# A change to a kernel

A Trainium2 kernel in raw Bass. Each change is traced through the code before it is run; then its result is given, and at the end why.

## The inputs

From the reference program:

~~~python
D_MODEL = 1024
BATCH = 1
SEQ = 256
DEPTH = 2
DEC_BATCH = 8
DEC_SEQ = 4
PAST_LEN = 2048
PAGE_SIZE = 128
N_BRANCH = 4
BRANCH_WIDTH = D_MODEL // N_BRANCH
EPS = 1e-6
GLA_HEADS = 4
GLA_HEAD_K = BRANCH_WIDTH // GLA_HEADS // 2
GLA_HEAD_V = BRANCH_WIDTH // GLA_HEADS
GLA_GATE_RANK = 16
GLA_GATE_TAU = 16.0
GLA_CHUNK = 32
MLA_HEADS = 4
MLA_NOPE_DIM = 64
MLA_ROPE_DIM = 32
MLA_V_DIM = BRANCH_WIDTH // MLA_HEADS
MLA_Q_LORA = 256
MLA_KV_LORA = 128
ROPE_THETA = 10000.0
Q_BLOCK = 128
RWKV_HEADS = 4
RWKV_HEAD = BRANCH_WIDTH // RWKV_HEADS
RWKV_DECAY_LORA = 64
RWKV_A_LORA = 64
RWKV_GATE_LORA = 128
RWKV_LN_EPS = 64e-5
MLSTM_HEADS = 4
MLSTM_HEAD_QK = BRANCH_WIDTH // MLSTM_HEADS
MLSTM_HEAD_V = BRANCH_WIDTH // MLSTM_HEADS
MLSTM_CHUNK = 64
MEM_LEN = 256
CA_HEADS = 4
CA_HEAD_DIM = D_MODEL // CA_HEADS
D_FF = 2816
CONV_W = 3
GLA_SIZES = (GLA_HEADS * GLA_HEAD_K, GLA_HEADS * GLA_HEAD_K, GLA_HEADS * GLA_HEAD_V, GLA_GATE_RANK, GLA_HEADS * GLA_HEAD_V)
~~~

The reference program's inputs, by name, type and shape:

~~~text
x_prompt: float32 [1, 256, 1024]
x_sample: float32 [8, 4, 1024]
mem_prompt: float32 [1, 256, 1024]
cache_ckv: float32 [2, 160, 128, 128]
cache_kpe: float32 [2, 160, 128, 32]
page_table: int32 [8, 16]
cache_mem_k: float32 [2, 8, 256, 4, 256]
cache_mem_v: float32 [2, 8, 256, 4, 256]
state_gla: float32 [2, 8, 4, 32, 64]
state_rwkv: float32 [2, 8, 4, 64, 64]
state_rwkv_shift: float32 [2, 8, 1024]
state_mlstm_c: float32 [2, 8, 4, 64, 64]
state_mlstm_n: float32 [2, 8, 4, 64]
state_mlstm_m: float32 [2, 8, 4]
state_conv: float32 [2, 8, 2, 2816]
norm_pre_mix: float32 [2, 1024]
norm_post_mix: float32 [2, 1024]
norm_pre_ca: float32 [2, 1024]
norm_post_ca: float32 [2, 1024]
norm_pre_ffn: float32 [2, 1024]
norm_post_ffn: float32 [2, 1024]
w_in: float32 [2, 1024, 7352]
gla_w_gate2: float32 [2, 16, 128]
gla_b_gate: float32 [2, 128]
gla_norm: float32 [2, 64]
mla_norm_q: float32 [2, 256]
mla_norm_kv: float32 [2, 128]
mla_w_uq: float32 [2, 256, 384]
mla_w_uk: float32 [2, 4, 128, 64]
mla_w_uv: float32 [2, 4, 128, 64]
rwkv_mu: float32 [2, 1024]
rwkv_w0: float32 [2, 256]
rwkv_w2: float32 [2, 64, 256]
rwkv_a0: float32 [2, 256]
rwkv_a2: float32 [2, 64, 256]
rwkv_g2: float32 [2, 128, 256]
rwkv_k_k: float32 [2, 256]
rwkv_k_a: float32 [2, 256]
rwkv_r_k: float32 [2, 4, 64]
rwkv_ln_w: float32 [2, 256]
rwkv_ln_b: float32 [2, 256]
mlstm_i_bias: float32 [2, 4]
mlstm_f_bias: float32 [2, 4]
mlstm_norm: float32 [2, 256]
w_branch: float32 [2, 4, 256, 1024]
w_out: float32 [2, 1024, 1024]
ca_norm_mem: float32 [2, 1024]
ca_w_q: float32 [2, 1024, 1024]
ca_w_k: float32 [2, 1024, 1024]
ca_w_v: float32 [2, 1024, 1024]
ca_w_o: float32 [2, 1024, 1024]
ffn_w_up: float32 [2, 1024, 5632]
ffn_conv_w: float32 [2, 3, 2816]
ffn_conv_b: float32 [2, 2816]
ffn_w_down: float32 [2, 2816, 1024]
~~~

## The kernel

This version passes the check below. Parts that the changes do not touch are left out, as marked.

~~~python
from contextlib import ExitStack
import numpy as np
import concourse.bass as bass
from concourse import mybir
F32 = mybir.dt.float32
I32 = mybir.dt.int32
ALU = mybir.AluOpType
ACT = mybir.ActivationFunctionType
AX = mybir.AxisListType
P = 128
D = 1024
KD = D // P
L = 2
TP, NB, TS = 256, 8, 4
# ... lines 15 to 21 stand in the diff
KF = FF // P
MEM = 256
CH = 64
NCH = TP // CH
# ... lines 26 to 30 left out
SCALE_MLA = 96.0 ** -0.5
SCALE_CA = 256.0 ** -0.5
GQ, GK, GR, CQ, CKV, MIX1, MIX2, MQ, MK, MO, RW = 0, 1, 2, 4, 6, 7, 8, 9, 11, 13, 15
# ... lines 34 to 36 left out
for _name, _n in (("pre_mix", 8), ("post_mix", 8), ("pre_ca", 8), ("post_ca", 8), ("pre_ffn", 8), ("post_ffn", 8),
# ... lines 38 to 56 left out
SLOT = 16
RING = 5
ROW = 160
GEMM_BANKS = 4
def plan():
    tiles, at = [], 0
    def add(stage, index, n, reader, hold=False):
        nonlocal at
        tiles.append((stage, index, at, n, reader))
        if not hold:
            at += n
# ... lines 68 to 76 left out
    for j in range(KD):
        add("mem_k", j, KD, "act")
    for half in range(2):
        add("mem_v", (half, 0), 4 * KD, "act", hold=True)
        add("mem_v", (half, 1), 4 * KD, "act")
    for stage in ("out", "ca_q", "ca_o"):
        for j in range(KD):
            add(stage, j, KD, "act")
    for j in range(KF):
        add("ffn_a", j, KD, "act")
        add("ffn_g", j, KD, "dve")
    for j in range(KD):
        add("down", j, KF, "act")
    return tiles, at
MEM_SQUARES_AT, MEM_SUMS_AT = (2, 3), (3, 3)
TILES, NBLOCK = plan()
NSLOT = -(-NBLOCK // SLOT)
READER = [t[4] for t in TILES]
# ... lines 95 to 100 stand in the diff
                not any(u[2] < end and u[2] + u[3] > s * SLOT for u in TILES[g + 1:]))
STAGES = {
    "norm_squares": ("pre_mix_sq", "mem_sq", "post_mix_sq", "pre_ca_sq", "post_ca_sq", "pre_ffn_sq", "post_ffn_sq"),
    "norm_sums": ("pre_mix_ss", "mem_ss", "post_mix_ss", "pre_ca_ss", "post_ca_ss", "pre_ffn_ss", "post_ffn_ss"),
# ... lines 105 to 125 left out
def program(nc, t_in, t_out):
    with ExitStack() as ctx:
# ... lines 128 to 135 left out
        def at(name, n=1):
            return S(name), n + PLACE.get(name, 0)
        ring = sb("weight_ring", [P, RING, SLOT * P])
# ... lines 139 to 142 left out
        X = sb("x_residual", [P, KD, N])
        H = sb("h_normed", [P, KD, N])
        O = sb("o_branches", [P, KD, N])
        SQ = sb("squares", [P, KD, N])
# ... lines 147 to 149 left out
        RS = sb("rstd", [P, N])[:, :]
        r_hs = sb("rwkv_last_rows", [P, 8, NB])
# ... lines 152 to 154 left out
        ps = ctx.enter_context(nc.psum_tensor("banks", [P, 8, 512], F32))
        def carve(word, *shape):
            n = int(np.prod(shape))
            assert word + n <= WORK, (word, n)
            a = work[:, word:word + n]
            if len(shape) == 2:
                a = a.rearrange("p (a b) -> p a b", a=shape[0])
            elif len(shape) == 3:
                a = a.rearrange("p (a b c) -> p a b c", a=shape[0], b=shape[1])
            return a, word + n
        def C(name, n=None, rows=P, r0=0):
            n = {"ident": P, "ones": P}.get(name, 1) if n is None else n
            return con[r0:r0 + rows, CON[name]:CON[name] + n]
        def V(name, j=0, rows=P):
            return vec[0:rows, VEC[name] + j:VEC[name] + j + 1]
        def M(name, a, b, r0=0, r1=P):
            return mat[r0:r1, MAT[name] + a:MAT[name] + b]
# ... lines 172 to 180 stand in the diff
        g_t3, w0 = carve(w0, N)
        g_cum, w0 = carve(w0, N)
        g_eb, w0 = carve(w0, N)
        g_enb, w0 = carve(w0, N)
        g_ebe, w0 = carve(w0, N)
        g_q, w0 = carve(w0, N)
        g_k, w0 = carve(w0, N)
        g_ke, w0 = carve(w0, N)
        g_ktok, w0 = carve(w0, 3, P)
        g_att, w0 = carve(w0, 3, 512)
        sqf = SQ[:, :, :].rearrange("p a b -> p (a b)")
        g_vb = sqf[:, 0:4 * NB * 64].rearrange("p (h n) -> p h n", h=4)
        g_st, w0 = carve(w0, NCH + 1, 64)
        g_ra, w0 = carve(w0, 2, N)
        g_s0, w0 = carve(w0, NB, 64)
        g_s1, _ = carve(g0, NB, 64)
        m_cqn, w0 = carve(g0, 2, N)
        m_qn, w0 = carve(w0, 2, N)
        m_rr, w0 = carve(w0, 2, N)
        m_ta, w0 = carve(w0, N)
        m_tb, w0 = carve(w0, N)
        m_kt, _ = carve(g0, 4, 512)
        m_ck, w0 = carve(w0, N)
        m_cktok, w0 = carve(w0, 3, P)
        m_kp, w0 = carve(w0, N)
        m_qp, w0 = carve(w0, N)
        m_ql, w0 = carve(w0, 4, N)
# ... lines 208 to 221 stand in the diff
        m_po = sqf[:, 1152:1152 + NS]
        m_pot = sqf[0:NS, 1280:1280 + P]
        m_os = sqf[0:64, 1408:1408 + P]
        m_row = sqf[0:1, 1536:1536 + P]
        m_tops = sqf[0:1, 1664:1664 + NS]
        m_sums = sqf[:, 1700:1702]
        m_recs = sqf[0:64, 1702:1703]
        m_krt = sqf[:, 1792:2304]
        m_kr = [O[:, :, :].rearrange("p a b -> p (a b)")[:, 4 * N + i * 512:4 * N + (i + 1) * 512] for i in range(2)]
        prf = PR[:, :, :].rearrange("p a b -> p (a b)")
        l_x, l_t = O[:, 2, :], O[:, 3, :]
# ... lines 233 to 238 left out
        l_g, w0 = carve(m_end, N)
        l_mo, w0 = carve(w0, 1 + NB)
        l_m0, w0 = carve(w0, NB)
        assert L_WORK + 8500 <= m_end
        w0 = L_WORK
        l_gw, w0 = carve(w0, 24)
        l_kw, w0 = carve(w0, 3, 256)
        l_w, w0 = carve(w0, 4, 416)
        l_vb, w0 = carve(w0, 4, NB * 64)
        l_c0, w0 = carve(w0, 2, NB * 64)
        l_n0, w0 = carve(w0, 2, NB)
        l_nbc, w0 = carve(w0, 2, NB, 64)
        l_so, w0 = carve(w0, 2, NB)
        l_qw, w0 = carve(w0, 2, NS)
        l_den, w0 = carve(w0, 2, N)
        l_h, w0 = carve(w0, 2, N)
        l_r, w0 = carve(w0, 2, N)
        l_cp, w0 = carve(w0, 2, 64)
        l_np, w0 = carve(w0, 2)
        r_tw, w0 = carve(0, N)
        r_sg, w0 = carve(w0, N)
        r_s, w0 = carve(w0, 2, N)
        r_a, w0 = carve(w0, 2, N)
        r_g, w0 = carve(w0, 2, N)
        r_kk, w0 = carve(w0, 2, N)
        r_t, w0 = carve(w0, 2, N)
        r_cs, w0 = carve(w0, 2, N)
        r_csx, w0 = carve(w0, 2, N)
        r_cse, w0 = carve(w0, 2, N)
        r_rk, w0 = carve(w0, 2, N)
        r_al, w0 = carve(w0, 2, N)
        r_be, w0 = carve(w0, 2, N)
        r_ka, w0 = carve(w0, 2, N)
        r_rh, w0 = carve(w0, 2, N)
        r_bo, w0 = carve(w0, 2, N)
        r_d = work[:, w0 - 5 * 2 * N:w0 - 5 * 2 * N + 8 * (EXT - 1)].rearrange("p (a b) -> p a b", a=8)
        r_tok, w0 = carve(w0, 4, 256)
        r_at, w0 = carve(w0, 4, P)
        r_tm, w0 = carve(w0, 4, P)
        r_tt, w0 = carve(w0, 4, P)
        r_x, w0 = carve(w0, 4, P)
        r_off, w0 = carve(w0, 4, P)
        r_bt, w0 = carve(w0, 4, P)
        r_rb, w0 = carve(w0, 4, P)
        r_rkm, w0 = carve(w0, 4, P)
        r_bv, w0 = carve(w0, 256)
        r_gt, w0 = carve(w0, 2, P)
        r_u, w0 = carve(w0, 256)
        r_st, w0 = carve(w0, 2, 64)
        r_s0, w0 = carve(w0, 2, NB * 64)
        r_ub = prf[:, 0:2048].rearrange("p (h n) -> p h n", h=4)
        r_vb = prf[:, 2048:4096].rearrange("p (h n) -> p h n", h=4)
        r_sh, w0 = carve(w0, 8, 1 + NB)
        r_tok2, w0 = carve(w0, 4, 256)
        r_bv2, w0 = carve(w0, 256)
        r_gt2, w0 = carve(w0, 2, P)
# ... lines 295 to 301 left out
        c_mem, w0 = carve(0, KD, MEM)
        c_mkt, w0 = carve(w0, KD, MEM)
        c_mv, w0 = carve(w0, 2, D)
        c_rs = c_mv[:, 0, 0:MEM]
        c_kv = []
        for i in range(4):
            a, w0 = carve(w0, 2 * D)
            c_kv.append(a)
        c_pts, w0 = carve(w0, NB, 2, P)
        c_mx, w0 = carve(w0, 8)
# ... lines 312 to 319 stand in the diff
        f_a, w0 = carve(w0, 2, EXC)
        f_c, w0 = carve(w0, 2, EXC - 2)
        f_s, w0 = carve(w0, KF, 2 * NB)
        f_o, w0 = carve(w0, KF, 2 * (1 + NB))
# ... lines 324 to 333 left out
        def bc(ap, shape):
            return ap.broadcast_to(shape)
# ... lines 336 to 348 left out
        def dma(eng, name, dst, src):
            dq[name] = dq.get(name, 0) + 16
            eng.dma_start(dst, src).then_inc(S(name), 16)
        with nc.Block() as block:
            @block.sync
            def _(sp):
                sp.dma_start(con[:, :], t_in["const"]).then_inc(S("load_once"), 16)
                sp.dma_start(X[:, :, :], t_in["x"]).then_inc(S("load_once"), 16)
                sp.dma_start(pages[:, :], t_in["pages"]).then_inc(S("load_once"), 16)
                sp.wait_ge(*at("load_once", 48))
        with nc.Fori(0, L) as layer:
            def dram(name, group=t_in):
                a = group[name][bass.ds(layer, 1)]
                k = len(a.shape)
                if k == 3:
                    return a.rearrange("o p a -> (o p) a")
                if k == 4:
                    return a.rearrange("o p a b -> (o p) a b")
                return a.rearrange("o p a b c -> (o p) a b c")
            def dram_out(name):
                return dram(name, t_out)
            with nc.Block() as block:
                @block.sync
                def _(sp):
                    def slot(s):
                        if s >= RING:
                            sp.wait_ge(*at("gemm_done", slot_done(s - RING)))
                        src = t_in["w"][bass.ds(layer, 1), s].rearrange("o p a -> (o p) a")
                        sp.dma_start(ring[:, s % RING, :], src).then_inc(S(f"slot_full{s % RING}"), 16)
                    def cache(b):
                        at_b = [sp.value_load(pages[0:1, b * PAGES + p:b * PAGES + p + 1], min_val=0, max_val=POOL - 1)
                                for p in range(PAGES)]
                        if b >= KV_SLOTS:
                            sp.wait_ge(*at("mla_pv", b - KV_SLOTS + 1))
# ... lines 383 to 404 stand in the diff
                    dma(pool, "stores", dram_out("gla_p"), g_st[:, NCH, :])
                    dma(pool, "stores", dram_out("gla_s"), g_s1[:, :, :])
                    pool.wait_ge(*at("mla_norm"))
                    dma(pool, "stores", dram_out("ckv"), m_ck[:, :])
                    dma(pool, "stores", dram_out("kpe"), m_kp[0:32, :])
                    pool.wait_ge(*at("mla_done"))
                    pool.wait_ge(*at("stores", 64))
                    dma(pool, "load_ml", l_c0[:, :, :], dram("ml_c"))
                    dma(pool, "load_ml", l_n0[:, :, :], dram("ml_n"))
                    pool.wait_ge(*at("ml_state"))
                    dma(pool, "stores_ml", dram_out("ml_c_s"), l_c0[:, :, :])
                    dma(pool, "stores_ml", dram_out("ml_n_s"), l_n0[:, :, :])
                    dma(pool, "stores_ml", dram_out("ml_c_p"), l_cp[:, :, :])
                    dma(pool, "stores_ml", dram_out("ml_n_p"), l_np[:, :])
                    dma(pool, "stores_ml", dram_out("ml_m_ps"), l_mo[0:4, :])
# ... lines 420 to 445 left out
                def _(pe):
                    mm = nc.tensor.matmul
                    def add(out, lhs, rhs):
                        return mm(out, lhs, rhs, start=False, stop=True, skip_group_check=True)
                    def put(out, lhs, rhs):
                        return mm(out, lhs, rhs, start=True, stop=True, skip_group_check=True)
                    def turn(out, in_):
                        k = in_.shape[0]
                        return nc.tensor.transpose(out, in_, ident[0:k, 0:k])
                    fences = [0]
                    def fence(ins):
                        fences[0] += 1
                        ins.then_inc(S("rows_free"), 1)
                        pe.wait_ge(*at("rows_free", fences[0]))
# ... lines 460 to 462 left out
                    def gemm(g, rhs, lhs=None, width=N, normed=None):
                        stage, _, first, n, _ = TILES[g]
# ... lines 465 to 468 left out
                        if lhs is None:
                            for k in range(n):
                                slot_here(first + k)
                                if normed:
                                    pe.wait_ge(*at(normed + "_done", k + 1))
# ... lines 474 to 481 left out
                        last.then_inc(S("gemm_done"), 1)
                    def slot_here(i):
                        s = i // SLOT
                        if s >= arrived[0]:
                            pe.wait_ge(*at(f"slot_full{s % RING}", 16 * (s // RING + 1)))
# ... lines 487 to 560 left out
                    mm(ps[:, 2, 0:N], C("ones"), SQ[:, 3, :], start=False, stop=True)
                    put(ps[:, 3, 0:N], C("ones"), SQ[:, 4, :]).then_inc(S("mla_ss"), 1)
                    pe.wait_ge(*at("mla_norm"))
                    for j in range(4):
                        for k in range(2):
                            last = mm(ps[:, 2 + j, 0:N], M("uq", k * 512 + j * P, k * 512 + (j + 1) * P), m_cqn[:, k, :],
                                      start=k == 0, stop=k == 1)
                    pe.wait_ge(*at("gla_done"))
                    for i, (c0, n) in enumerate(TT):
                        last = turn(ps[0:n, 6, i * P:(i + 1) * P], m_ck[:, c0:c0 + n])
# ... lines 571 to 573 left out
                        hb, hp = 64 * (h % 2), h // 2
                        last = put(ps[:, h, 0:N], M("uk", hp * P, (hp + 1) * P, hb, hb + 64), m_qn[hb:hb + 64, hp, :])
                    last.then_inc(S("mla_ql"), 1)
                    pe.wait_ge(*at("mla_qlc"))
                    for qt in range(2):
                        nk = (qt + 1) * P
# ... lines 580 to 595 stand in the diff
                                          start=b == 0, stop=b == qt)
                        last.then_inc(S("mla_ol"), 1)
                    pe.wait_ge(*at("mla_qs"))
                    def q_rows(b, k):
                        c = 64 * b + 48 - 16 * k
                        return m_qz[:, c:c + 64]
                    for b in range(NB):
                        out = ps[64 * (b % 2):64 * (b % 2) + 64, 7, NS * (b // 2):NS * (b // 2) + NS]
                        mm(out, q_rows(b, 0), m_ck[:, TP:N], start=b < 2, stop=False, skip_group_check=True)
                        add(out, m_qpz[0:32, 64 * b:64 * b + 64], m_kp[0:32, TP:N])
                    add(ps[:, 7, 0:P], ident, C("bias_own", P)).then_inc(S("mla_own"), 1)
# ... lines 607 to 624 left out
                    def maxima(g):
                        pe.wait_ge(*at("mla_top", g + 1))
                        turn(ps[0:1, 7, 0:P], m_top[:, g:g + 1]).then_inc(S("mla_topt"), 1)
                    def maxima_back(g):
                        pe.wait_ge(*at("mla_max_s", g + 1))
                        turn(ps[:, 7, P:P + 1], m_row).then_inc(S("mla_maxt"), 1)
                    def attend(g):
# ... lines 632 to 634 left out
                        turn(ps[0:NS, 7, 2 * P:3 * P], m_po).then_inc(S("mla_pt_s"), 1)
# ... lines 636 to 638 left out
                        for b in (2 * g, 2 * g + 1):
# ... lines 640 to 645 left out
                            last.then_inc(S("mla_pv"), 1)
                    def outputs(g):
                        pe.wait_ge(*at("mla_os", g + 1))
                        turn(ps[:, 7, 0:64], m_os).then_inc(S("mla_ot"), 1)
# ... lines 650 to 692 left out
                    for h in range(4):
                        if h >= 2:
                            pe.wait_ge(*at("ml_w", h - 1))
                        bias, qk = ps[:, 4 + h % 2, :], ps[:, 6 + h % 2, :]
# ... lines 697 to 885 left out
                    gates = tiles_of("gate", "up")
# ... lines 887 to 891 left out
                    for g, t in gates[1:]:
                        if t == ("up", (0, 2)) + t[2:]:
                            pe.wait_ge(*at("rw_done"))
                        if t[0] == "gate":
                            gemm(g, lambda k: H[:, k, :])
                        else:
                            gemm(g, lambda k: O[:, 2 * t[1][1] + k, :])
                            if t[1] == MEM_SUMS_AT:
                                sum_squares("mem", sq=c_mkt)
                    for g, t in tiles_of("mem_k"):
                        gemm(g, lambda k: c_mem[:, k, :], width=MEM, normed="mem" if t[1] == 0 else None)
                    for g, t in tiles_of("mem_v"):
                        tok = t[1][1]
                        gemm(g, None, lhs=lambda k: c_mem[:, k, tok * P:(tok + 1) * P])
                    pe.wait_ge(*at("mixed", KD))
                    projection("out", lambda k: PR[:, k, :], "post_mix")
                    sum_squares("pre_ca")
                    for g, t in tiles_of("ca_q"):
                        gemm(g, lambda k: H[:, k, :], normed="pre_ca" if t[1] == 0 else None)
                    read_done(pe, "ca_q")
                    for qt in range(2):
# ... lines 913 to 926 stand in the diff
                                for b in range(2):
                                    last = mm(ps[:, 6 + d // 4, d % 4 * P:(d % 4 + 1) * P], c_mv[:, b, d * P:(d + 1) * P],
                                              c_pt[:, b, h, :], start=b == 0, stop=b == 1)
                        last.then_inc(S("ca_o"), 1)
                    pe.wait_ge(*at("ca_oc", 2))
                    def mem_scores(g):
                        for b in (2 * g, 2 * g + 1):
                            pe.wait_ge(*at(f"ca_full{b % 4}", 16 * (b // 4 + 1)))
                            k_t = c_kv[b % 4].rearrange("p (a s) -> p a s", a=KD)
                            for h in range(4):
                                for j in range(2):
                                    last = mm(ps[32 * h:32 * h + 32, g, b % 2 * MEM:(b % 2 + 1) * MEM], O[:, 2 * h + j, TP:N],
# ... lines 939 to 975 left out
                def _(act):
# ... lines 977 to 980 left out
                    def wait(name, n=1):
                        act.wait_ge(*at(name, n))
                    def tile_ready(g):
                        wait("gemm_done", g + 1)
                    def rms(name, rs=RS):
                        wait(name + "_ss")
                        step(A(rs, ps[:, 7, 0:rs.shape[1]], ACT.Sqrt, bias=eps, scale=1.0 / D), name + "_rstd")
                    def squares(name, src, gained, sq=SQ, after=None):
                        for k in range(KD):
                            if after:
                                wait(after, k + 1)
                            step(A(sq[:, k, :], src[:, k, :], ACT.Square), name + "_sq")
                            step(A(gained[:, k, :], src[:, k, :], ACT.Identity, scale=V(name, k)))
                    def into(stage, dst, name=None):
                        for g, t in tiles_of(stage):
                            tile_ready(g)
                            src = ps[:, g % GEMM_BANKS, 0:N]
                            if name:
                                step(A(SQ[:, t[1], :], src, ACT.Square), name + "_sq")
# ... lines 1000 to 1013 stand in the diff
                            f = ACT.Silu if j in (GR, GR + 1) else ACT.Sigmoid if j in (MO, MO + 1) else ACT.Copy
                            step(A(PR[:, j, :], src[:, 0:N], f), "bank_read_act")
                    wait("gla_abs")
                    step(A(g_t3, g_t2, ACT.Exp))
                    step(A(g_t3, g_t3, ACT.Ln, bias=one), "gla_log")
                    for g, t in tiles_of("in_tok"):
                        if t[1] == 1:
                            wait("gla_cum")
                            step(A(g_eb, g_cum, ACT.Exp, scale=1.0 / 16))
                            step(A(g_enb, g_cum, ACT.Exp, scale=-1.0 / 16))
                            step(A(g_ebe, g_t2, ACT.Exp, scale=1.0 / 16), "gla_exp")
# ... lines 1025 to 1028 left out
                    step(A(SQ[:, 0:2, :], ps[:, 6:8, 0:N], ACT.Square), "gla_sq")
                    step(A(SQ[:, 2:5, :], PR[:, CQ:CQ + 3, :], ACT.Square), "mla_sq")
                    wait("gla_ss")
                    step(A(g_ra, ps[:, 0:2, 0:N], ACT.Ln, bias=eps, scale=1.0 / 64))
                    step(A(g_ra, g_ra, ACT.Exp, scale=-0.5), "gla_r")
                    wait("mla_ss")
                    step(A(m_rr[:, 0, :], ps[:, 2, 0:N], ACT.Ln, bias=eps, scale=1.0 / 256))
                    step(A(m_rr[:, 1, :], ps[:, 3, 0:N], ACT.Ln, bias=eps, scale=1.0 / 128))
                    step(A(m_rr, m_rr, ACT.Exp, scale=-0.5), "mla_r")
                    wait("mla_ql")
                    copy(m_ql, ps[:, 0:4, 0:N], "mla_qlc")
                    for qt in range(2):
# ... lines 1041 to 1048 stand in the diff
                                 "mla_ptc" if b == qt else None)
                        wait("mla_ol", qt + 1)
                        copy(m_ol[:, :, qt * P:(qt + 1) * P], ps[:, 6, :].rearrange("p (h t) -> p h t", h=4), "mla_olc")
                    def exps(g):
                        wait("mla_nm", g + 1)
                        step(A(m_ps, ps[:, g, :], ACT.Exp, bias=m_top[:, g:g + 1], scale=SCALE_MLA, accum_out=m_sums[:, 0:1]))
                        step(A(m_po, m_own[:, NS * g:NS * g + NS], ACT.Exp, bias=m_top[:, g:g + 1], scale=SCALE_MLA,
                               accum_out=m_sums[:, 1:2]), "mla_p_s")
                    wait("ml_abs")
                    step(A(l_t[0:4, :], l_t[0:4, :], ACT.Exp))
                    step(A(l_t[0:4, :], l_t[0:4, :], ACT.Ln, bias=one[0:4, :]), "ml_log")
                    for b in range(NB):
                        if b == 3:
                            wait("ml_rows")
                            step(A(l_rows[0:4, :], l_rows[0:4, :], ACT.Exp), "ml_exp")
# ... lines 1064 to 1141 left out
                    for g, t in tiles_of("gate"):
# ... lines 1143 to 1147 left out
                        if (d, n) == MEM_SQUARES_AT:
                            wait("load_mem", 16)
                            squares("mem", c_mem, c_mem, c_mkt)
                        if (d, n) == MEM_SUMS_AT:
                            rms("mem", c_rs)
                    for g, t in tiles_of("mem_k"):
                        tile_ready(g)
                        copy(c_mkt[:, t[1], :], ps[:, g % GEMM_BANKS, 0:MEM], "bank_read_act")
                    for g, t in tiles_of("mem_v"):
# ... lines 1157 to 1159 left out
                    into("out", O, "post_mix")
                    rms("post_mix")
                    squares("pre_ca", X, H, after="post_mix_done")
                    rms("pre_ca")
                    into("ca_q", O)
# ... lines 1165 to 1172 stand in the diff
                        copy(H[:, :, qt * P:(qt + 1) * P].rearrange("p (a d) t -> p a d t", a=2),
                             ps[:, 6:8, :].rearrange("p a (d t) -> p a d t", d=4), "ca_oc")
                    for g in range(NB // 2):
                        wait("ca_max_s", g + 1)
                        for b in (2 * g, 2 * g + 1):
                            step(A(c_ps[:, b, :], ps[:, g, b % 2 * MEM:(b % 2 + 1) * MEM], ACT.Exp, bias=c_nm[:, b:b + 1],
                                   scale=SCALE_CA, accum_out=c_sum[:, b:b + 1]), "ca_p_s" if b % 2 else None)
# ... lines 1180 to 1182 left out
                    copy(H[:, :, TP:N].rearrange("p (h j) t -> p j h t", j=2),
                         ps[:, 1, 0:256].rearrange("p (j h t) -> p j h t", j=2, h=4), "ca_oc_s")
                    into("ca_o", O, "post_ca")
                    rms("post_ca")
                    squares("pre_ffn", X, H, after="post_ca_done")
# ... lines 1188 to 1205 left out
                def _(dve):
                    step = Steps(dve, "dve_step")
                    v = nc.vector
                    def wait(name, n=1):
                        dve.wait_ge(*at(name, n))
                    def tt(out, a, b, op, signal=None):
                        step(v.tensor_tensor(out, a, b, op), signal)
                    def ts(out, a, s1, s2, op0, op1=None, signal=None):
                        if op1 is None:
                            step(v.tensor_scalar(out, a, s1, None, op0), signal)
                        else:
                            step(v.tensor_scalar(out, a, s1, s2, op0, op1), signal)
                    def stt(out, a, s, b, op0, op1, signal=None):
                        step(v.scalar_tensor_tensor(out, a, s, b, op0, op1), signal)
                    def copy(out, in_, signal=None):
                        step(v.tensor_copy(out, in_), signal)
                    def fill(out, value, signal=None):
                        step(v.memset(out, value), signal)
                    MUL, ADD, SUB, MAX, MIN = ALU.mult, ALU.add, ALU.subtract, ALU.max, ALU.min
                    def normed(name, dst, rs=RS):
                        wait(name + "_rstd")
                        step(v.reciprocal(rs, rs))
                        for k in range(KD):
                            tt(dst[:, k, :], dst[:, k, :], rs, MUL, name + "_done")
                    def residual(name):
                        wait(name + "_rstd")
                        step(v.reciprocal(RS[:, :], RS[:, :]))
                        for k in range(KD):
# ... lines 1234 to 1243 stand in the diff
                    wait("gla_log")
                    stt(g_t2, g_t1, 0.0, g_t3, MIN, SUB)
                    step(v.tensor_tensor_scan(g_cum, C("reset", N), g_t2, 0.0, MUL, ADD))
                    tt(chunks(g_t2), bc(chunks(g_cum)[:, :, CH - 1:CH], [P, NCH, CH]), chunks(g_cum), SUB)
# ... lines 1248 to 1253 left out
                    tt(g_vb.rearrange("p h (b v) -> p h b v", b=NB)[0:NS],
                       VT[0:NS, 2, 0:256].rearrange("p (h o v) -> p h o v", h=4, o=1).broadcast_to([NS, 4, NB, 64]),
                       C("batch", NB, NS).rearrange("p (o b u) -> p o b u", o=1, u=1).broadcast_to([NS, 4, NB, 64]), MUL)
# ... lines 1257 to 1288 left out
                    tt(m_ta, ps[:, 4, 0:N], C("cos", N), MUL)
                    tt(m_tb, ps[:, 5, 0:N], C("sin", N), MUL)
                    tt(m_qp, m_ta, m_tb, ADD)
# ... lines 1292 to 1296 left out
                    for h in range(4):
                        copy(qpz[0:32, :, 0, TS * h:TS * h + TS], smp(m_qp)[32 * h:32 * h + 32])
                    for k in range(1, 4):
                        copy(qpz[32 * k:32 * k + 32, :, k, :], qpz[0:32, :, 0, :])
                    wait("mla_qlc")
                    for h in range(4):
                        copy(m_qz[:, 0:64 * NB].rearrange("p (b z) -> p b z", b=NB)[:, :, 48 + TS * h:48 + TS * h + TS],
                             smp(m_ql[:, h, :]), "mla_qs" if h == 3 else None)
# ... lines 1305 to 1316 stand in the diff
                            wait("pages_turned", 5 * (b - 2) + 1)
                        copy(m_kr[b % 2].rearrange("p (g r) -> p g r", r=32), kv[b % KV_SLOTS][:, :, P:ROW], "rotated_packed")
                    pack_rotated(0)
                    pack_rotated(1)
                    ts(l_x[0:4, :], PR[0:4, MIX2, :], V("f_bias", 0, 4), None, ADD)
# ... lines 1322 to 1324 left out
                    step(v.tensor_reduce(m_otop, ps[:, 7, 0:P].rearrange("p (g k) -> p g k", k=NS), AX.X, MAX), "mla_own_max")
# ... lines 1326 to 1329 left out
                    ts(ext_prompt(l_ie[0:4]), PR[0:4, MIX1, 0:TP], V("i_bias", 0, 4), None, ADD)
                    ts(ext_sample(l_ie[0:4]), smp(PR[0:4, MIX1, :]), V("i_bias", 0, 4), None, ADD)
# ... lines 1332 to 1353 left out
                    for g in range(NB // 2):
# ... lines 1355 to 1365 left out
                        if g:
                            wait("mla_pv", 2 * g)
# ... lines 1368 to 1371 left out
                        wait("mla_pv", 2 * g + 2)
# ... lines 1373 to 1533 left out
                    for hp in range(2):
                        stt(r_t[:, hp, :], r_a[:, hp, :], V("ln_w", hp), r_s[:, hp, :], MUL, MUL)
                        stt(r_t[:, hp, :], r_t[:, hp, :], V("ln_b", hp), r_bo[:, hp, :], ADD, ADD)
                    tt(O[:, 4:6, :], r_t, r_g, MUL, "rw_done")
                    for g, t in tiles_of("up"):
                        d, n = t[1]
                        wait("gemm_done", g + 1)
                        wait("bank_read_act", READ_NO[g - 1])
                        dst = PR[:, d, :] if n == 0 else RS[:, :]
                        tt(dst, ps[:, g % GEMM_BANKS, 0:N], SQ[:, n, :], MUL, "bank_read_dve")
                        if n:
                            tt(PR[:, d, :], PR[:, d, :], RS[:, :], ADD, "mixed" if n == 3 else None)
                        if (d, n) == MEM_SUMS_AT:
                            normed("mem", c_mem, c_rs)
                    residual("post_mix")
# ... lines 1549 to 1559 stand in the diff
                        step(v.tensor_reduce(c_mx[:, b2], ps[:, g, :].rearrange("p (b s) -> p b s", b=2), AX.X, MAX))
                        ts(c_nm[:, b2], c_mx[:, b2], -SCALE_CA, None, MUL, signal="ca_max_s")
                        wait("ca_p_s", g + 1)
                        step(v.reciprocal(c_rec[:, b2], c_sum[:, b2]))
                        tt(c_rec[:, b2], c_rec[:, b2], C("mem_own", NB)[:, b2], MUL)
                        tt(c_ps[:, b2, :], c_ps[:, b2, :], c_rec[:, b2].rearrange("p (b o) -> p b o", o=1).broadcast_to([P, 2, MEM]),
                           MUL, "ca_pn_s")
                        wait("ca_pt_s", g + 1)
                        copy(c_pts[:, b2, :, :], ps[:, 4 + g, :].rearrange("p (b s r) -> p b s r", b=2, s=2), "ca_pts")
                    residual("post_ca")
                    normed("pre_ffn", H)
# ... lines 1571 to 1574 left out
                    g_tiles = tiles_of("ffn_g")
                    for k in range(KF + 1):
                        if k < KF:
                            a = f_a[:, k % 2, :]
                            copy(per_batch(a[:, 2 + TP:EXC], 2 + TS)[:, :, 0:2], per_batch(f_s[:, k, :], 2))
                            wait("bank_read_act", READ_NO[tiles_of("ffn_a")[k][0]])
# ... lines 1581 to 1588 left out
                        if k >= 1:
# ... lines 1590 to 1592 left out
                            wait("gemm_done", g + 1)
# ... lines 1594 to 1598 left out
            with nc.Block() as block:
                @block.gpsimd
                def _(pool):
# ... lines 1602 to 1605 left out
        with nc.Block() as block:
            @block.sync
            def _(sp):
                sp.dma_start(t_out["y"], X[:, :, :]).then_inc(S("store_y"), 16)
                sp.wait_ge(S("store_y"), 16)
# ... lines 1611 to 1618 left out
    def put(name, a):
        c[:a.shape[0], CON[name]:CON[name] + a.shape[1]] = a
    i = np.arange(P)
    row, col = i[:, None], i[None, :]
# ... lines 1623 to 1625 left out
    same, r4, c4 = row // CH == col // CH, row[:NS], col[:, :NS]
# ... lines 1627 to 1650 left out
        at = CON["sel_p"] + h // 2 * P + h % 2 * 64
# ... lines 1652 to 1674 left out
def stream(i, l):
# ... lines 1676 to 1687 left out
    gate = blocks(w[:, o_g:]).reshape(4, KD, KD, P, P)
# ... lines 1689 to 1699 left out
def kernel(**inputs):
# ... lines 1701 to 1751 left out
    two = lambda t: np.ascontiguousarray(t.reshape(L, NB, 2, P, 64).transpose(0, 3, 2, 1, 4).reshape(L, P, 2, NB * 64))
# ... lines 1753 to 1760 left out
    t_in = {k: nc.dram_tensor("in_" + k, t.shape, mybir.dt.from_np(t.dtype), kind="ExternalInput").ap()
# ... lines 1762 to 1769 left out
    two = lambda t: t.reshape(L, 2, 64, 2, -1, 64).transpose(0, 4, 3, 1, 2, 5).reshape(L, -1, 4, 64, 64)
    shift = o["shift_ps"].transpose(0, 3, 2, 1).reshape(L, 1 + NB, D)
    rows = lambda t: t.transpose(0, 3, 2, 1).reshape(L, -1, 4, 64)
    conv = o["conv_ps"].transpose(0, 3, 2, 1).reshape(L, 1 + NB, 2, FF)
    mm = tok(o["ml_m_ps"])
# ... lines 1775 to 1785 left out
~~~

## The check

Each version is built for the chip and then run in the instruction-level simulator with its race detector on. The run must end, and the outputs must be finite and agree with the reference within bounds. A version can fail by a data race, a semaphore race, a deadlock, NaN or inf, wrong values, a read of memory that it has not written, or a refusal by the build. The simulator fills memory that was never written with NaN and refuses most reads of bytes that still belong to an earlier tile.

## Change 1, to the kernel above

~~~diff
--- before.py
+++ after.py
@@ -15,7 +15,7 @@
 NS = NB * TS
 N = TP + NS
 PAGES, PAGE = 16, 128
-KV_SLOTS = 4
+KV_SLOTS = 5
 POOL = NB * PAGES * 5 // 4
 KEYS = PAGES * PAGE
 FF = 2816
@@ -95,6 +95,8 @@
 READ_NO = [READER[:g].count(READER[g]) + 1 for g in range(len(TILES))]
 def tiles_of(*stages):
     return [(g, t) for g, t in enumerate(TILES) if t[0] in stages]
+N_IN = next(t[2] for t in TILES if t[0] == "gate") // SLOT
+LENT = next(s for s in range(N_IN, N_IN + RING) if s % RING + 1 < RING)
 def slot_done(s):
     end = min((s + 1) * SLOT, NBLOCK)
     return next(g + 1 for g, t in enumerate(TILES) if t[2] + t[3] >= end and
@@ -172,9 +174,11 @@
         ident = C("ident")
         eps, eps_r, one = C("eps"), C("eps_r"), C("one")
         kv, w0 = [], 0
-        for i in range(KV_SLOTS):
+        for i in range(KV_SLOTS - 1):
             a, w0 = carve(w0, PAGES, ROW)
             kv.append(a)
+        lent = ring[:, LENT % RING:LENT % RING + 2, :].rearrange("p a b -> p (a b)")
+        kv.append(lent[:, 0:PAGES * ROW].rearrange("p (g r) -> p g r", g=PAGES))
         g0 = w0
         g_t1, w0 = carve(g0, N)
         g_t2, w0 = carve(w0, N)
@@ -208,14 +212,11 @@
         m_qz, w0 = carve(w0, 64 * NB + 48)
         m_qpz, w0 = carve(w0, 64 * NB)
         m_ol, w0 = carve(w0, 4, N)
-        m_mx, w0 = carve(w0, 4)
-        m_nm, w0 = carve(w0, 4)
-        m_sum, w0 = carve(w0, 4)
-        m_rec, w0 = carve(w0, 4)
         m_top, w0 = carve(w0, NB // 2)
         m_otop, m_end = carve(w0, NB // 2)
-        m_p = sqf[:, 0:1024].rearrange("p (h s) -> p h s", h=4)
-        m_pt = sqf[:, 1024:2048].rearrange("p (b h t) -> p b h t", b=2, h=4)
+        m_p = [sqf[:, i * 1024:(i + 1) * 1024].rearrange("p (h s) -> p h s", h=4) for i in range(2)]
+        m_pt, _ = carve(g0, 2, 4, P)
+        m_mx, m_nm, m_sum, m_rec = ([sqf[:, 2048 + 8 * k + 4 * i:2052 + 8 * k + 4 * i] for i in range(2)] for k in range(4))
         m_ps = sqf[:, 0:512]
         m_pts = sqf[:, 512:1024].rearrange("p (i r) -> p i r", i=4)
         m_own = sqf[:, 1024:1024 + P]
@@ -312,8 +313,8 @@
         c_nm, w0 = carve(w0, 8)
         c_sum, w0 = carve(w0, 8)
         c_rec, w0 = carve(w0, 8)
-        c_p = sqf[:, 0:1024].rearrange("p (h s) -> p h s", h=4)
-        c_pt = sqf[:, 1024:2048].rearrange("p (b h t) -> p b h t", b=2, h=4)
+        c_p = [sqf[:, i * 1024:(i + 1) * 1024].rearrange("p (h s) -> p h s", h=4) for i in range(2)]
+        c_pt = c_pts[:, 0:4, :, :].rearrange("p (b g) s r -> p b (g s) r", b=2)
         c_ps = sqf[:, 0:NB * MEM].rearrange("p (b s) -> p b s", b=NB)
         c_po = sqf[:, NB * MEM:NB * MEM + 256]
         f_f, w0 = carve(0, KF, N)
@@ -383,22 +384,23 @@
                         for p, page in enumerate(at_b):
                             src = t_in["pool"][bass.ds(layer, 1), bass.ds(page, 1)].rearrange("o g p a -> (o g p) a")
                             sp.dma_start(kv[b % KV_SLOTS][:, p, :], src).then_inc(S(f"kv_full{b % KV_SLOTS}"), 16)
-                    n_in = tiles_of("gate")[0][1][2] // SLOT
-                    for s in range(n_in):
+                    for s in range(N_IN):
                         slot(s)
-                    for b in range(KV_SLOTS):
+                    for b in range(KV_SLOTS - 1):
                         cache(b)
-                    for s in range(n_in, n_in + RING):
+                    for s in range(N_IN, LENT):
                         slot(s)
-                    for b in range(KV_SLOTS, NB):
+                    sp.wait_ge(*at("gemm_done", slot_done(LENT + 1 - RING)))
+                    for b in range(KV_SLOTS - 1, NB):
                         cache(b)
-                    for s in range(n_in + RING, NSLOT):
+                    sp.wait_ge(*at("mla_pv", KV_SLOTS))
+                    for s in range(LENT, NSLOT):
                         slot(s)
                 @block.gpsimd
                 def _(pool):
                     dma(pool, "load_vec", vec[:, :], dram("vec"))
+                    dma(pool, "load_shift", r_hs[:, :, :], dram("shift"))
                     dma(pool, "load_mat", mat[:, :], dram("mat"))
-                    dma(pool, "load_shift", r_hs[:, :, :], dram("shift"))
                     dma(pool, "load_gla", g_s0[:, :, :], dram("gla"))
                     dma(pool, "load_m0", l_m0[0:4, :], dram("ml_m"))
                     pool.wait_ge(*at("gla_state"))
@@ -580,16 +582,20 @@
                         q = slice(qt * P, (qt + 1) * P)
                         for h in range(4):
                             r = slice(32 * h, 32 * h + 32)
-                            put(ps[:, h, 0:nk], m_ql[:, h, q], m_ck[:, 0:nk])
-                            add(ps[:, h, 0:nk], m_qp[r, q], m_kp[r, 0:nk])
-                            last = add(ps[:, h, q], ident, C("bias_tok", P))
+                            out = ps[:, 2 * qt + h // 2, h % 2 * 256:h % 2 * 256 + nk]
+                            put(out, m_ql[:, h, q], m_ck[:, 0:nk])
+                            add(out, m_qp[r, q], m_kp[r, 0:nk])
+                            last = add(out[:, q], ident, C("bias_tok", P))
                         last.then_inc(S("mla_s"), 1)
+                    for qt in range(2):
                         pe.wait_ge(*at("mla_pn", qt + 1))
                         for b in range(qt + 1):
                             for h in range(4):
-                                last = turn(ps[:, 4 + b, h * P:(h + 1) * P], m_p[:, h, b * P:(b + 1) * P])
+                                last = turn(ps[:, 4 + b, h * P:(h + 1) * P], m_p[qt][:, h, b * P:(b + 1) * P])
                         last.then_inc(S("mla_pt"), 1)
                         pe.wait_ge(*at("mla_ptc", qt + 1))
+                        if qt:
+                            pe.wait_ge(*at("mla_olc"))
                         for h in range(4):
                             for b in range(qt + 1):
                                 last = mm(ps[:, 6, h * P:(h + 1) * P], m_cktok[:, b, :], m_pt[:, b, h, :],
@@ -913,14 +919,18 @@
                         q = slice(qt * P, (qt + 1) * P)
                         for h in range(4):
                             for j in range(2):
-                                last = mm(ps[:, h, 0:MEM], O[:, 2 * h + j, q], c_mkt[:, 2 * h + j, :], start=j == 0, stop=j == 1)
+                                last = mm(ps[:, 2 * qt + h // 2, h % 2 * MEM:(h % 2 + 1) * MEM], O[:, 2 * h + j, q],
+                                          c_mkt[:, 2 * h + j, :], start=j == 0, stop=j == 1)
                         last.then_inc(S("ca_s"), 1)
+                    for qt in range(2):
                         pe.wait_ge(*at("ca_pn", qt + 1))
                         for b in range(2):
                             for h in range(4):
-                                last = turn(ps[:, 4 + b, h * P:(h + 1) * P], c_p[:, h, b * P:(b + 1) * P])
+                                last = turn(ps[:, 4 + b, h * P:(h + 1) * P], c_p[qt][:, h, b * P:(b + 1) * P])
                         last.then_inc(S("ca_pt"), 1)
                         pe.wait_ge(*at("ca_ptc", qt + 1))
+                        if qt:
+                            pe.wait_ge(*at("ca_oc"))
                         for h in range(4):
                             for j in range(2):
                                 d = 2 * h + j
@@ -1000,14 +1010,18 @@
                                 step(A(dst[:, t[1], :], src, ACT.Identity, scale=V(name, t[1])), "bank_read_act")
                             else:
                                 copy(dst[:, t[1], :], src, "bank_read_act")
+                    for k in range(KD):
+                        step(A(SQ[:, k, :], X[:, k, :], ACT.Square), "pre_mix_sq")
                     wait("load_vec", 16)
-                    squares("pre_mix", X, H)
+                    for k in range(KD):
+                        step(A(H[:, k, :], X[:, k, :], ACT.Identity, scale=V("pre_mix", k)))
                     rms("pre_mix")
-                    wait("halo")
                     for g, t in tiles_of("in"):
                         tile_ready(g)
                         j, src = t[1], ps[:, g % GEMM_BANKS, :]
                         if j >= RW:
+                            if j == RW:
+                                wait("halo")
                             step(A(ext_prompt(RE[:, j - RW, :]), src[:, 0:TP], ACT.Copy))
                             copy(ext_sample(RE[:, j - RW, :]), per_batch(src[:, TP:N], TS), "bank_read_act")
                         else:
@@ -1041,8 +1055,10 @@
                         nk = (qt + 1) * P
                         wait("mla_max", qt + 1)
                         for h in range(4):
-                            step(A(m_p[:, h, 0:nk], ps[:, h, 0:nk], ACT.Exp, bias=m_nm[:, h:h + 1], scale=SCALE_MLA,
-                                   accum_out=m_sum[:, h:h + 1]), "mla_p" if h == 3 else None)
+                            c = h % 2 * 256
+                            step(A(m_p[qt][:, h, 0:nk], ps[:, 2 * qt + h // 2, c:c + nk], ACT.Exp, bias=m_nm[qt][:, h:h + 1],
+                                   scale=SCALE_MLA, accum_out=m_sum[qt][:, h:h + 1]), "mla_p" if h == 3 else None)
+                    for qt in range(2):
                         wait("mla_pt", qt + 1)
                         for b in range(qt + 1):
                             copy(m_pt[:, b, :, :], ps[:, 4 + b, :].rearrange("p (h t) -> p h t", h=4),
@@ -1165,8 +1181,10 @@
                     for qt in range(2):
                         wait("ca_max", qt + 1)
                         for h in range(4):
-                            step(A(c_p[:, h, :], ps[:, h, 0:MEM], ACT.Exp, bias=c_nm[:, h:h + 1], scale=SCALE_CA,
-                                   accum_out=c_sum[:, h:h + 1]), "ca_p" if h == 3 else None)
+                            c, k = h % 2 * MEM, 4 * qt + h
+                            step(A(c_p[qt][:, h, :], ps[:, 2 * qt + h // 2, c:c + MEM], ACT.Exp, bias=c_nm[:, k:k + 1],
+                                   scale=SCALE_CA, accum_out=c_sum[:, k:k + 1]), "ca_p" if h == 3 else None)
+                    for qt in range(2):
                         wait("ca_pt", qt + 1)
                         copy(c_pt, ps[:, 4:6, :].rearrange("p b (h t) -> p b h t", h=4), "ca_ptc")
                         wait("ca_o", qt + 1)
@@ -1234,10 +1252,10 @@
                             tt(O[:, k, :], O[:, k, :], RS[:, :], MUL)
                             tt(X[:, k, :], X[:, k, :], O[:, k, :], ADD, name + "_done")
                     wait("load_vec", 16)
+                    normed("pre_mix", H)
                     wait("load_shift", 16)
                     fill(RE[:, :, 0:1], 0.0)
                     copy(RE[:, :, 1 + TP:EXT].rearrange("p a (b t) -> p a b t", t=1 + TS)[:, :, :, 0], r_hs[:, :, :], "halo")
-                    normed("pre_mix", H)
                     wait("gla_z")
                     ts(g_t1, ps[:, 4, 0:N], V("gla_b"), None, ADD)
                     stt(g_t2, g_t1, -1.0, g_t1, MUL, MIN, "gla_abs")
@@ -1305,12 +1323,16 @@
                     for qt in range(2):
                         nk = (qt + 1) * P
                         wait("mla_s", qt + 1)
-                        step(v.tensor_reduce(m_mx[:, :], ps[:, 0:4, 0:nk], AX.X, MAX))
-                        ts(m_nm, m_mx, -SCALE_MLA, None, MUL, signal="mla_max")
+                        step(v.tensor_reduce(m_mx[qt].rearrange("p (a b) -> p a b", a=2),
+                                             ps[:, 2 * qt:2 * qt + 2, :].rearrange("p a (b s) -> p a b s", b=2)[:, :, :, 0:nk],
+                                             AX.X, MAX))
+                        ts(m_nm[qt], m_mx[qt], -SCALE_MLA, None, MUL, signal="mla_max")
+                    for qt in range(2):
+                        nk = (qt + 1) * P
                         wait("mla_p", qt + 1)
-                        step(v.reciprocal(m_rec, m_sum))
-                        tt(m_p[:, :, 0:nk], m_p[:, :, 0:nk],
-                           m_rec.rearrange("p (h o) -> p h o", o=1).broadcast_to([P, 4, nk]), MUL, "mla_pn")
+                        step(v.reciprocal(m_rec[qt], m_sum[qt]))
+                        p = m_p[qt][:, :, 0:nk]
+                        tt(p, p, m_rec[qt].rearrange("p (h o) -> p h o", o=1).broadcast_to([P, 4, nk]), MUL, "mla_pn")
                     def pack_rotated(b):
                         wait(f"kv_full{b % KV_SLOTS}", 16 * PAGES * (b // KV_SLOTS + 1))
                         if b >= 2:
@@ -1549,11 +1571,14 @@
                     normed("pre_ca", H)
                     for qt in range(2):
                         wait("ca_s", qt + 1)
-                        step(v.tensor_reduce(c_mx[:, 0:4], ps[:, 0:4, 0:MEM], AX.X, MAX))
-                        ts(c_nm[:, 0:4], c_mx[:, 0:4], -SCALE_CA, None, MUL, signal="ca_max")
+                        q = slice(4 * qt, 4 * qt + 4)
+                        step(v.tensor_reduce(c_mx[:, q], ps[:, 2 * qt:2 * qt + 2, :].rearrange("p a (b s) -> p (a b) s", b=2), AX.X, MAX))
+                        ts(c_nm[:, q], c_mx[:, q], -SCALE_CA, None, MUL, signal="ca_max")
+                    for qt in range(2):
                         wait("ca_p", qt + 1)
-                        step(v.reciprocal(c_rec[:, 0:4], c_sum[:, 0:4]))
-                        tt(c_p, c_p, c_rec[:, 0:4].rearrange("p (h o) -> p h o", o=1).broadcast_to([P, 4, MEM]), MUL, "ca_pn")
+                        q = slice(4 * qt, 4 * qt + 4)
+                        step(v.reciprocal(c_rec[:, q], c_sum[:, q]))
+                        tt(c_p[qt], c_p[qt], c_rec[:, q].rearrange("p (h o) -> p h o", o=1).broadcast_to([P, 4, MEM]), MUL, "ca_pn")
                     for g in range(NB // 2):
                         b2 = slice(2 * g, 2 * g + 2)
                         wait("ca_ss_s", 2 * g + 2)
~~~

### Trace

1. The hunks, in order.
 - KV_SLOTS goes from 4 to 5. N_IN and LENT become module constants.
 - Four page buffers stay carved. The fifth is a view of ring slots LENT%5 and the one after it.
 - m_mx, m_nm, m_sum and m_rec move to sqf 2048 onward, m_p is doubled in sqf 0:2048, and m_pt moves to g0.
 - c_p is doubled in sqf, and c_pt moves into c_pts.
 - The sync queue's order of slots and caches changes, and load_shift moves before load_mat.
 - PE, ACT and DVE loops for MLA and CA are split into scores/max/exp first and the rest second. Scores for qt use banks 2qt and 2qt+1. Waits on mla_olc and ca_oc are added.
 - pre_mix squares run before load_vec. The halo wait moves to j == RW, and DVE runs normed("pre_mix") before the halo.

2. Lent space. Two ring slots are 2 x 16 x 128 = 4096 words and one page set is 16 x 160 = 2560, so the view fits. `s % RING + 1 < RING` keeps the pair contiguous. Work space: m_end falls by 16 words, since g0 = 4 x 2560 = 10240 is unchanged. `assert L_WORK + 8500 <= m_end` now needs L_WORK <= 10240 + 6936 - 8500 = 8676. L_WORK's line is left out, so this stays open by 16 words.

3. Does the lent pair still hold weights when cache(4) writes it? Its earlier tenants are slots LENT-5 and LENT-4. The sync queue runs `sp.wait_ge(*at("gemm_done", slot_done(LENT + 1 - RING)))`. slot_done skips tiles that are followed by another reader of the slot, and gemm_done counts tiles in PE order, so both tenants are consumed.

4. Handing the pair back. `sp.wait_ge(*at("mla_pv", KV_SLOTS))` waits for 5, meaning batches 0 to 4 have finished their value products; batch 4 is the lent one. Its DVE read in pack_rotated(4) and its page turns feed batch 4's scores, so they come before. Then slot(LENT) loads. Counts: cache(5) uses kv 0 after mla_pv >= 1, cache(6) kv 1 after 2, cache(7) kv 2 after 3. pack_rotated(5) waits kv_full0 at 16 x 16 x 2 = 512, which matches.

5. Could PE need slot LENT or later before mla_pv reaches 5? N_IN is a floor, so a partly filled slot matters. The printed indices give 15 + 8 = 23 "in" tiles of 8 blocks, 184, which is 8 modulo 16. The in_tok size is in the omitted plan lines. A 32-block in_tok without padding gives 216, so N_IN = 13. Then 13 % 5 + 1 = 4, so LENT = 13, and blocks 208 to 215 would sit in an unloaded slot: PE would wait on slot_full3 while sync waits on mla_pv, a deadlock. With padding, or with 48 blocks, N_IN = 14. Then 14 % 5 = 4 gives LENT = 15, and slot 14 is loaded by `for s in range(N_IN, LENT)`, so nothing hangs.

6. That question cannot be settled from printed lines. The search in LENT and the extra loop do work only when N_IN % 5 == 4, which agrees with 14. The gate tiles themselves are first taken at `gates = tiles_of("gate", "up")`, after the MLA section in PE's program. No hang is proved.

7. MLA scores in PSUM. For qt 0, heads 0 and 1 use bank 0 at columns 0 and 256, and heads 2 and 3 use bank 1. For qt 1 they use banks 2 and 3. The Trainium skill's PSUM page says that first_mm clears a whole bank's bits, not its data. Each head's `put`, `add`, `add` finish before the next head's `put`, and TensorE matmuls complete in order, so no open sum is lost. Width 256 + 256 fills exactly 512 words. `out[:, q]` lies inside nk for both trips.

8. Bank conflicts. PE passes `mla_qlc` before writing 0 to 3. DVE reduces banks 0-1 after mla_s 1 while PE writes 2-3. ACT's exp on 0-1 follows mla_max 1, and DVE is then only on 2-3. Turns write banks 4 and 5. The second trip's turns follow mla_ptc 1, so ACT has read them. Bank 6's second write waits for `mla_olc` 1, which replaces the ordering the old score loop gave.

9. Is there a cycle? PE: s1, s2, pn1, pt1, ptc1, ol1, pn2, pt2, ptc2, olc1, ol2. ACT: max1, p1, max2, p2, pt1, ptc1, ol1, olc1, pt2. DVE: s1, max1, s2, max2, p1, pn1, p2, pn2. Every wait has an earlier supplier, so this loop terminates.

10. SBUF overlaps. m_pt is 1024 words at g0, over m_cqn (576) and part of m_qn. Both are consumed by PE before mla_ql, which precedes mla_pt. m_kt shares g0. Its copies need page turns that PE issues after mla_ol 2, so PE's reads of m_pt are over. m_p[1] is sqf 1024:2048 and meets m_own, m_po and m_krt. Those follow mla_own or page turns, later in PE order than mla_pt 2. The small vectors end at 2080 of 2304. m_krt's 1792:2304 covers them, but m_rec is last read before mla_pn 2.

11. Operands. The max reads [P,2,2,nk] into [P,2,2], one PSUM input and SBUF out; widths agree. m_nm is written before ACT reads it as bias, and m_sum is written by accum_out before the reciprocal.

12. CA. The same schedule uses c_nm and c_sum columns 4qt+h, up to 7 of 8. `ca_oc` 1 protects banks 6-7. c_pt is c_pts[0:4], 4 x 2 x 128 = 1024 words, and (g s) merges at stride 128. Sample writes to c_pts come after ca_pt_s, which PE issues after `pe.wait_ge(*at("ca_oc", 2))`. c_ps over c_p comes after that wait too.

13. Start of the layer. Squares need only X. The gained H writes wait load_vec and still precede rms on ACT. DVE's normed follows pre_mix_rstd. RE's halo columns are disjoint from the columns ACT writes, and ACT waits halo at the first RW tile. load_shift has its own semaphore, so the swap of loads changes no count.

14. Weighing. The riskiest access is the page set in ring slots, closed by the gemm_done wait before it and mla_pv 5 after it. What remains is the partial slot of step 5, which would hang at once for one layout of hidden tiles, and the 16 words of step 2. The printed lines establish no failure, so the forecast is a pass with deadlock as the main alternative.

Verdict before the run: it passes the check (chance of passing: 68 in 100).

### Result

The version failed with a data race.

~~~text
PsumBankConflict: PSUM bank conflict (core 0): PE WRITE(banks) and the earlier PE WRITE(banks) both use PSUM bank 0, partitions 0-31, and nothing orders them: the earlier instruction is PE instruction #330 and engine PE is only synchronized with PE instructions through #328. PSUM collision: two Tensor Engine matmuls from different row tiles (stationary operands at SBUF partitions 0 and 32, tiling mode 32x128) write the same PSUM bank quadrant (partitions 0-127 and 0-127) without ordering. The PE array runs different row tiles of one tiling mode concurrently; on trn2 this is NRT error 1004 (PSUM_COLLISION) at 4 or more fp32 columns per matmul and silently wrong sums at 1-2 columns.
Prior Instruction I-3225 :  PE Matmult out=[dt.float32@banks_set:[[4096, 128], [1, 128]]] in=[dt.float32@work_set+13216:[[17500, 32], [1, 128]], dt.float32@work_set+13504:[[17500, 32], [1, 128]]] start_tensor_calc=False stop_tensor_calc=True tile_size=(32, 128) tile_position=(0, 0) 
Current Instruction I-3228 :  PE Matmult out=[dt.float32@banks_set+256:[[4096, 128], [1, 128]]] in=[dt.float32@work_set+573216:[[17500, 32], [1, 128]], dt.float32@work_set+573504:[[17500, 32], [1, 128]]] start_tensor_calc=False stop_tensor_calc=True tile_size=(32, 128) tile_position=(32, 0) 
~~~

## Trying a fix

The message names two unordered PE writes in PSUM bank 0: I-3225 at offset 0 with row tile 0, and I-3228 at offset 256 with row tile 32. Both have 32-row operands, so they are `add(out, m_qp[r, q], m_kp[r, 0:nk])` for heads 0 and 1 of qt 0. Steps 7 and 8 of the trace take completion in order as enough. The PSUM page of the Trainium skill excepts different row tiles. The new `out`, with bank `2 * qt + h // 2`, puts two heads in one bank; before, each head had its own. The bias add and head 1's `put` lie between but carry no wait. Banks 1, 2 and 3 have the same slip. A repair must wait within each pair. `fence` does that and keeps the bank layout, so qt 1's scores still avoid banks 0 and 1. The CA scores use all 128 rows and need nothing.

~~~diff
--- before.py
+++ after.py
@@ -585,5 +585,7 @@
                             out = ps[:, 2 * qt + h // 2, h % 2 * 256:h % 2 * 256 + nk]
                             put(out, m_ql[:, h, q], m_ck[:, 0:nk])
-                            add(out, m_qp[r, q], m_kp[r, 0:nk])
+                            rotated = add(out, m_qp[r, q], m_kp[r, 0:nk])
+                            if h % 2 == 0:
+                                fence(rotated)
                             last = add(out[:, q], ident, C("bias_tok", P))
                         last.then_inc(S("mla_s"), 1)
~~~

Heads 0 and 2 signal `rows_free` on their rotary matmul, and PE waits for it before the odd head writes that bank. The counter in `fence` numbers the four new waits itself, and no instruction gets a second increment, since `mla_s` stays on head 3. The wait needs only an earlier PE matmul, so it adds no cycle. The remaining risk lies in faults after this point: the lent ring slots and the moved buffers. Chance of passing: 72 in 100.

The patched version passed the check.

The run confirms that completion waits within the pairs clear the report on bank 0, and no such report came for the other three score banks; it was not run on a chip. The patch cures the fault and keeps the change whole. It adds four waits per layer, and each also holds the even head's bias add. Fencing that bias add instead would hold only the next `put`; that form was not run. The sentence "A repair must wait within each pair" is too strict: separate banks for the two row tiles would also remove the conflict. The cause's "Steps 7 and 8 of the trace take completion in order as enough" fits step 7 alone; step 8 compares PE with ACT and DVE.

## Why change 1 failed

The deciding rule, in the message and on the PSUM page of the Trainium skill, is that different row tiles of one tiling mode must not write one bank quadrant unordered. Before the change `ps[:, h, 0:nk]` gave each row tile its own bank.

The page measures error 1004 for such writes at 4 or more columns; here there are 128. Whether the full-height `add` and `put` between the two keep them apart on a chip was not tested here.

The trace in hindsight. Step 7 went wrong at "Each head's `put`, `add`, `add` finish before the next head's `put`": no wait makes them finish first, and completion in program order does not keep different row tiles from running at the same time. It checked the accumulate bits and the width, not the row tiles. The operands `m_qp[r, q]`, the bank index `h // 2` and the existing `fence` on `rows_free` showed the hazard before the run. Step 14's "The printed lines establish no failure" was therefore false, and it named the page set in the ring slots as the riskiest access when the shared score banks were.

Step 8 is titled bank conflicts, yet it compares PE with ACT and DVE and never PE with PE. Step 10 orders the `m_kt` copies after PE's reads of `m_pt` by turns whose lines are not printed, so it claimed more than was shown.

The hang held open in steps 5 and 6, and the 16 words of step 2, are not faults in the simulator: the patched version keeps those lines and passes. The sum in step 2 is right, 10240 + 6936 = 17176.

To carry over. When a change packs several PSUM outputs into one bank, list the start partition and row count of every matmul's operands writing there; two different row tiles of one mode that write the same bank quadrant need a completion wait or an explicit drain between them, or separate banks or quadrants, and PE queue order does not replace these.
